# A change to a kernel

A Trainium2 kernel in raw Bass. Each change is traced through the code before it is run; then its result is given, and at the end why.

## The inputs

From the reference program:

~~~python
D_MODEL = 1024
BATCH = 1
SEQ = 256
DEPTH = 1
EPS = 1e-6
CONV_WIDTH = 4
N_BRANCHES = 3
GMLP_WIDTH = D_MODEL
GMLP_GROUPS = 8
GMLP_GROUP_DIM = GMLP_WIDTH // GMLP_GROUPS
GMLP_CHUNK = 128
LRU_WIDTH = D_MODEL
LRU_HEADS = 8
LRU_HEAD_DIM = LRU_WIDTH // LRU_HEADS
LRU_C = 8.0
SSD_WIDTH = D_MODEL
SSD_HEAD_DIM = 64
SSD_HEADS = SSD_WIDTH // SSD_HEAD_DIM
SSD_GROUPS = 4
SSD_HEADS_PER_GROUP = SSD_HEADS // SSD_GROUPS
SSD_STATE = 128
SSD_CHUNK = 128
SSD_CONV_DIM = SSD_WIDTH + 2 * SSD_GROUPS * SSD_STATE
MLP_HIDDEN = 4 * D_MODEL
GMLP_IN = 2 * GMLP_WIDTH
LRU_IN = 2 * LRU_WIDTH
SSD_IN = SSD_WIDTH + SSD_CONV_DIM + SSD_HEADS
GATE_IN = N_BRANCHES * D_MODEL
D_IN = GMLP_IN + LRU_IN + SSD_IN + GATE_IN
SPLIT_POINTS = (GMLP_IN,
                GMLP_IN + LRU_IN,
                GMLP_IN + LRU_IN + SSD_WIDTH,
                GMLP_IN + LRU_IN + SSD_WIDTH + SSD_CONV_DIM,
                GMLP_IN + LRU_IN + SSD_IN)
HEAD_DIM = 64
ATT_HEADS = 8
D_FF = 2816
def setup_inputs(seed=0):
    out = dict(first_inputs(seed))
    for name, value in second_inputs(seed + 1).items():
        if name != "x":
            out[name + "_2"] = value
    return out
def setup_inputs(seed=0):
    import zlib
    import numpy as np
    out = dict(_drawn_inputs(seed))
    spreads = {}
    factors = {'lru_b_r': 8.0,
     'lru_b_i': 6.653,
     'rwkv_w2_2': 2.798,
     'rwkv_k_k_2': 2.768,
     'rwkv_lnx_w_2': 3.679,
     'rwkv_lnx_b_2': 22.2,
     'ffn2_post_g_2': 3.543,
     'attn_out_g_2': 2.824,
     'rwkv_r_k_2': 2.892}
    for name, (base, spread) in spreads.items():
        noise = np.random.default_rng([zlib.crc32(name.encode()), seed]).standard_normal(out[name].shape)
        drawn = base * np.exp(spread * noise) if base else spread * noise
        out[name] = __import__('jax').numpy.asarray(drawn.astype(out[name].dtype))
    for name, factor in factors.items():
        out[name] = (out[name] * factor).astype(out[name].dtype)
    return out
~~~

## The kernel

This version passes the check below. Parts that the changes do not touch are left out, as marked.

~~~python
from contextlib import ExitStack
import numpy as np
import concourse.bass as bass
from concourse import mybir
F32 = mybir.dt.float32
F32R = mybir.dt.float32r
BF16 = mybir.dt.bfloat16
ALU = mybir.AluOpType
ACT = mybir.ActivationFunctionType
AX_X = mybir.AxisListType.X
P = 128
T = 256
# ... lines 13 to 17 left out
WRING = 6
# ... lines 19 to 24 left out
ATT_HEADS = 8
HD = 64
AB = 4
RC = 64
NRC = T // RC
# ... lines 30 to 49 left out
        self.name, self.dram, self.first, self.n = name, dram, first, n
        self.start, self.slot, self.operand, self.kt, self.lead = start, slot, operand, kt, lead
class Mixed:
    def __init__(self, name, operand, hidden, order):
        self.name, self.operand, self.hidden, self.order = name, operand, hidden, order
        self.tile, self.slot = {}, {}
# ... lines 56 to 61 left out
class Plan:
    def __init__(self):
        self.segs, self.mixed, self.tiles, self.rings, self.before = {}, {}, [], [], []
# ... lines 65 to 79 left out
    def seg(self, name, dram, first, n, operand, kt=KB, lead=0, by_token=False, order=None):
        self.segs[name] = Segment(name, dram, first, n, len(self.tiles), len(self.rings), operand, kt, lead)
# ... lines 82 to 85 left out
    def mix(self, name, operand, hidden, order, dram):
        m = self.mixed[name] = Mixed(name, operand, hidden, order)
        self.phase()
        for at_, (kind, j) in enumerate(order):
            m.tile[kind, j], m.slot[kind, j] = len(self.tiles), len(self.rings)
            source, index = dram(kind, j)
# ... lines 92 to 95 left out
    order = [("up", 0), ("up", 1)]
# ... lines 97 to 102 left out
    order = [(kind, j) for j in (0, 1) for kind in ("gate", "up")]
# ... lines 104 to 108 left out
def plan():
# ... lines 110 to 133 left out
    p.seg("out_2", "w_out_2", 0, 8, "y_mix", by_token=True)
# ... lines 135 to 143 left out
def stream_parts(p, i=0):
    return 4 * p + 2 * sum(q < p for q in RENEWED) + i + 2 * (p in RENEWED and i > 2)
def turned_parts(p, i=0):
    return 4 * p + sum(q < p for q in RENEWED) + i + (p in RENEWED)
# ... lines 148 to 164 left out
    def settle(self, back=0):
        self.eng.wait_ge(self.sem, self.n - back)
SMALL_EVENTS = (
# ... lines 168 to 171 left out
    "v_mm v_gelu v_mean v_sq v_var v_sqrt v_norm rs_turned gws mix_mm "
    "lru_conv ri_mm ri_sig gated_in lru_at lru_q lru_sqrt "
    "hid_t hid_hi acc_done tok_ev tok_sq tok_sd turned op_hi inv_h inv_wide mean_h h_root gains_in x_gained "
# ... lines 175 to 181 stand in the diff
def allocate(nc, ctx):
    k = Kit()
    k.nc = nc
    def sb(name, shape, dtype=F32):
        return ctx.enter_context(nc.sbuf_tensor(name, shape, dtype))
    raw_at = -(-nc.sbuf_base // 32) * 32
    k.raw = sb("raw_ring", [P, WRING, TILE])
    k.wlo = nc.alloc_sbuf_tensor_at("weight_lo", [P, WRING, TILE], F32R, offset=raw_at)
    k.whi = sb("weight_hi", [P, WRING, TILE], F32R)
# ... lines 191 to 209 left out
    k.arena = sb("arena", [P, arena_floats + 6 * KB * T])
# ... lines 211 to 216 left out
    k.slots = [ctx.enter_context(nc.psum_tensor(f"product{i}", [P, 512], F32)) for i in range(RING)]
# ... lines 218 to 224 left out
    k.landed = [ctx.enter_context(nc.semaphore(f"landed{i}")) for i in range(WRING)]
    k.s = {name: ctx.enter_context(nc.semaphore(name)) for name in SMALL_EVENTS}
    k.plan = plan()
    k.segs, k.mixed = k.plan.segs, k.plan.mixed
# ... lines 229 to 231 left out
    k.before = k.plan.before
# ... lines 233 to 236 left out
    uses = {g.operand: g.start + g.n for g in k.segs.values()}
# ... lines 238 to 240 left out
    uses["hn"] = k.segs["gate_b"].start + 8
    uses["hn_mix"] = k.segs["att_v"].start + 4
# ... lines 243 to 313 left out
    k.en = region(17952, 8)
    k.kd = region(20000, 8)
    k.cb, k.aq = (k.arena[:, tail + at_:tail + at_ + 4096].rearrange("p (d c b w t) -> p d c b w t", d=2, c=NRC, b=AB, w=2)
# ... lines 317 to 334 left out
    k.xs, k.sa, k.st = units(0), units(512), units(2048)
# ... lines 336 to 342 left out
class Small:
    def __init__(self, k):
# ... lines 345 to 360 left out
        self.sp = s[:, 328:368]
# ... lines 362 to 382 left out
        self.h_inv = s[:, 600:602]
        self.h_invs = s[:, 600:604]
        self.x_inv = s[:, 602:604]
        self.x_ss = s[:, 604:608]
        self.warm = s[:, 608:609]
def sync_program(k, sp, a, out):
    qk = k.segs["qk"]
    late = ((k.gws, "gmlp_w"), (k.bs, "gmlp_b"), (k.blk[:], "blk"), (k.stack[:], "stack"), (k.ident[:], "ident"),
            (k.tri[:], "tri"), (k.wdt[:], "w_dt"), (Small(k).dtb_alog, "dt_rows"))
    sp.dma_start(k.x[:, 0:4, :], a["x"][:, 0:4, :]).then_inc(k.s["x_in"], 16)
    for t, (dram, index, w) in enumerate(k.plan.tiles):
        slot = t % WRING
        if t == 1:
            sp.dma_start(k.x[:, 4:8, :], a["x"][:, 4:8, :]).then_inc(k.s["x_half"], 16)
        for what in range(2):
            if t == qk.start + 4 * what + 10:
                sp.wait_ge(k.s["evacuated"], qk.slot + 4 * what + 4)
                if what:
                    sp.wait_ge(k.s["bonus_in"], 1)
                x, swapped = k.by_sine[what], k.swapped[what]
                for to, from_ in ((0, 32), (32, 0), (64, 96), (96, 64)):
                    sp.dma_start(swapped[to:to + 32], x[from_:from_ + 32]).then_inc(k.s["k_swap" if what else "q_swap"], 16)
        if t >= WRING:
            sp.wait_ge(k.s["tiles_used"], t - WRING + 1)
# ... lines 407 to 413 stand in the diff
        sp.dma_start(out[:, m, cols], k.x_tok[:, m, cols]).then_inc(k.s["x_in"], 16)
    sp.wait_ge(k.s["x_in"], 96)
def gpsimd_program(k, pool):
    def low_parts(first, last):
        for t in range(first, last):
            slot, w = t % WRING, k.widths[t]
            pool.wait_ge(k.s["hi_ready"], t + 1)
            for part in (slice(0, w // 2), slice(w // 2, w)):
                last = k.nc.gpsimd.tensor_tensor(k.wlo[:, slot, part], k.raw[:, slot, part],
                                                 k.whi[:, slot, part].bitcast(F32), ALU.subtract)
            last.then_inc(k.s["lo_ready"], 1)
    before_rwkv = k.segs["out_2"].start
    pool.wait_ge(k.s["op_ready"], KB)
    low_parts(1, before_rwkv)
# ... lines 428 to 434 stand in the diff
        k.nc.gpsimd.tensor_tensor(b_, chunks(k.ia[:, 4 * d:4 * d + 4, :]), chunks(k.en[:, 4 * d:4 * d + 4, :]),
                                  ALU.mult).then_inc(k.s["cb_made"], 1)
    pool.wait_ge(k.s["rope_ev"], 3)
    def first_inverse(j):
        if j >= 2:
            pool.wait_ge(k.s["u_mm"], 10 * (j // 2 - 1) + 9 + j % 2)
        for d in (1, 0):
            rows = slice(HD * d, HD * d + HD)
            pool.wait_ge(k.s["z_ev"], 4 * j + 4 - 2 * d)
            k.nc.gpsimd.tensor_tensor(k.nt[j % 2][rows], k.z4[j][rows, d, :, :, 0, :].rearrange("p h b t -> p (h b) t"),
                                      k.stack[rows].unsqueeze(1).to_broadcast([HD, 8, RC]), ALU.add).then_inc(k.s["nt_in"], 1)
            pool.wait_ge(k.s["nt_in"], 2 * j + 2 - d)
# ... lines 447 to 449 left out
    pool.wait_ge(k.s["cb_made"], 2)
    first_inverse(0)
    first_inverse(1)
    ahead = before_rwkv + 5
    low_parts(before_rwkv, ahead)
    pool.wait_ge(k.s["lo_ready"], ahead)
    first_inverse(2)
    first_inverse(3)
    low_parts(ahead, k.total)
def block_product(k, ps, slot, op, b, blocks):
    n = slice(b * P, (b + 1) * P)
# ... lines 461 to 464 left out
def leading(k, pe, t0, n0, op, kt):
    pe.wait_ge(k.s["lo_ready"], t0 + LEAD)
    for b in range(kt):
        pe.wait_ge(k.s["op_ready"], op.base + b + 1)
        for i in range(LEAD):
            last = block_product(k, k.product[n0 + i][:, 0:T], (t0 + i) % WRING, op, b, kt)
            if b == kt - 1:
                last.then_inc(k.s["tiles_used"], 1)
def tile_product(k, pe, t, n, op, kt, first=False):
# ... lines 474 to 476 left out
    for b in range(kt):
        if first:
            pe.wait_ge(k.s["op_ready"], op.base + b + 1)
        last = block_product(k, k.product[n][:, 0:T], t % WRING, op, b, kt)
    last.then_inc(k.s["tiles_used"], 1)
def high_products(k, slot, op, ps, b):
    weights, mm = slice(b * P, (b + 1) * P), k.nc.tensor.matmul
# ... lines 484 to 511 left out
def dense(k, pe, name, after=None, ahead=None):
    seg = k.segs[name]
# ... lines 514 to 528 left out
def token_product(k, pe, t, op, j, n, order, ready=None):
    mm, slot, b = k.nc.tensor.matmul, t % WRING, j % KB
    pe.wait_ge(k.s["lo_ready"], t + 1)
    if ready is None:
        pe.wait_ge(k.s["op_ready"], op.base + j + 1)
    else:
        pe.wait_ge(k.s["y_inner"], ready)
    for m, half in order:
        tok = slice(m * P, (m + 1) * P)
        hi, lo = op.hi[:, b, tok], op.lo[:, b, tok]
        ps, cols = k.bank[2 * m + half][:], slice(512 * half, 512 * half + 512)
        mm(ps, hi, k.whi[:, slot, cols], start=j == 0, stop=False)
        mm(ps, lo, k.whi[:, slot, cols], start=False, stop=False)
        last = mm(ps, hi, k.wlo[:, slot, cols], start=False, stop=j == n - 1)
        if j == n - 1 and (m, half) != (1, 1):
            last.then_inc(k.s["acc_done"], 1)
    if order[-1] == (1, 1):
        last.then_inc(k.s["tiles_used"], 1)
# ... lines 547 to 577 left out
def tensor_program(k, pe):
# ... lines 579 to 611 left out
        slot = (seg.start + b) % WRING
# ... lines 613 to 628 left out
    for two in (BY_TOKENS[0:2], BY_TOKENS[2:4]):
# ... lines 630 to 639 left out
    def cb(ch):
# ... lines 641 to 694 left out
    dense(k, pe, "u", after=ssd_inputs, ahead=v_taken)
# ... lines 696 to 761 left out
        elif i in (3, 5):
# ... lines 763 to 771 left out
        mm(k.bank[2 + b % 2][:, T:512], k.wi[:, b, :], k.xb[:, b, :], start=True, stop=True).then_inc(s["ri_mm"], 1)
    dense(k, pe, "gate_a", after=recurrent_gates)
    dense(k, pe, "branch_a")
# ... lines 775 to 783 stand in the diff
            token_product(k, pe, seg.start + b, k.made[seg.operand], b, seg.n, order)
        last_rows(seg.start + seg.n - 2, k.made[seg.operand], seg.n, order)
# ... lines 786 to 793 left out
    def mixed(name, order, scale_behind=None):
        m = k.mixed[name]
        op, hid = k.made[m.operand], k.made[m.hidden]
        n = sum(kind == "down" for kind, _ in m.order)
        first = m.order[0]
        leading(k, pe, m.tile[first], m.slot[first], op, KB)
        for kind, j in m.order[LEAD:]:
            t, slot = m.tile[kind, j], m.slot[kind, j]
            if kind == "down":
                if j == 0:
                    pe.wait_ge(s["evacuated"], m.slot[first] + LEAD)
                if j < n - 2:
                    token_product(k, pe, t, hid, j, n, order)
# ... lines 807 to 818 left out
    turn_stream(k, pe, FFN1_P, k.segs["rwkv_in"].slot, True)
# ... lines 820 to 826 left out
    both_rows = (slice(0, HD), slice(HD, P))
    def by_head(out, lhs, rhs, start=True, stop=True):
        for rows in (slice(0, HD), slice(HD, P)):
            last = mm(out[rows], lhs[rows], rhs[rows], start=start, stop=stop)
        return last
    def behind_rwkv(i):
        if i == LEAD:
            stream_scale(True)
        if i == 6:
            pe.wait_ge(s["rope_in"], 48)
            pe.wait_ge(s["lora_in"], 1)
            pe.wait_ge(s["evacuated"], k.segs["rwkv_in"].slot + LEAD)
            lora(0, k.us[:, 12, :], 0, both_rows).then_inc(s["lora_mm"], 1)
        if i == 9:
            pe.wait_ge(s["lora_sig"], 8)
            pe.wait_ge(s["evacuated"], k.segs["rwkv_in"].slot + 2)
# ... lines 843 to 845 left out
    def behind_qk(i):
        if i == 0:
# ... lines 848 to 852 left out
            for ch in range(NCH):
                for b in range(AB):
                    last = mm(k.bank[0][:, 8 * ch + 2 * b:8 * ch + 2 * b + 2], k.kk_sq[:, b, ch * P:(ch + 1) * P],
                              k.blk[:, ::HD], start=True, stop=True)
            last.then_inc(s["kk_norm"], 1)
        if i == 2:
            pe.wait_ge(s["lora_in"], 2)
            lora(2, k.us[:, 14, :], 2, (slice(0, P),)).then_inc(s["lora_mm"], 1)
# ... lines 861 to 869 left out
        if i == 7:
# ... lines 871 to 875 left out
            last.then_inc(s["bonus_mm"], 1)
    dense(k, pe, "qk", after=behind_qk)
    def values_by_token(i):
        seg, op = k.segs["att_v"], k.made["hn_mix"]
        t = seg.start + i
        slot = t % WRING
        pe.wait_ge(s["lo_ready"], t + 1)
        if i == 0:
            pe.wait_ge(s["evacuated"], k.segs["qk"].slot + 6)
# ... lines 885 to 898 left out
    def scores(n):
        if n:
            pe.wait_ge(s["s_red"], 2 * n)
            pe.wait_ge(s["bc_ev"], 3)
# ... lines 903 to 912 left out
    def turned_probabilities(h):
        pe.wait_ge(s["s_exp"], h + 1)
        if h:
            pe.wait_ge(s["o_ev"], h)
# ... lines 917 to 931 left out
    def attention(p):
# ... lines 933 to 936 left out
        else:
            if h < ATT_HEADS:
# ... lines 939 to 942 left out
            if 2 <= h < ATT_HEADS + 2:
                weighted_values(h - 2)
    def attention_by_feature():
        pe.wait_ge(s["o_fin"], 1)
        pe.wait_ge(s["bc_ev"], 6)
        for b in range(AB):
            chunks = k.turn_bank[b // 2][:, (b % 2) * T:(b % 2 + 1) * T].rearrange("p (c t) -> p c t", c=NRC)
# ... lines 950 to 953 left out
    half = lambda n: slice(HD * n, HD * n + HD)
    chunk = lambda d, j: NRC - 1 - j if d else j
# ... lines 956 to 962 left out
    SPARE_BANKS = (k.bank[2], k.slots[1])
    def chunk_products(j, d, banks):
        c_ = chunk(d, j)
        for b in range(AB):
            for h in range(2):
                last = mm(banks[h][:, b * P:(b + 1) * P], k.cb[half(h), d, c_, b].rearrange("p w t -> p (w t)"),
                          k.aq[half(h), d, c_, b].rearrange("p w t -> p (w t)"), start=True, stop=True)
        last.then_inc(s["aq_mm"], 1)
    def keys_by_token(j, banks):
        for d in range(2):
            for b in range(AB):
                last = k.nc.tensor.transpose(banks[d][:, b * P:(b + 1) * P],
                                             k.cb[:, d, chunk(d, j), b].rearrange("p w t -> p (w t)"), k.ident[:])
        last.then_inc(s["bc_mm"], 1)
    def values_window(n):
        bank = k.slots[1]
        pe.wait_ge(s["bc_ev"], 4)
        if n:
            pe.wait_ge(s["v_tok_ev"], n)
# ... lines 982 to 989 left out
        last.then_inc(s["v_tok_mm"], 1)
# ... lines 991 to 994 left out
    def level_left(j, level):
        pe.wait_ge(s["t_ev"], nth(j, level, 5))
        if level == 1:
            pe.wait_ge(s["z_ev"], (8, 8, 12, 14)[j])
            pe.wait_ge(s["bc_ev"], 2)
        per_unit(LANES[j % 2][1], k.nt[j % 2], k.tc[j % 2]).then_inc(s["u_mm"], 1)
    def level_both(j, level):
        pe.wait_ge(s["u_ev"], nth(j, level, 5))
        if level == 1:
            pe.wait_ge(s["tt_first"], j + 1)
        else:
            pe.wait_ge(s["tt_ev"], nth(j, level - 1, 5))
        per_unit(LANES[j % 2][0], k.uc[j % 2], k.ttc[j]).then_inc(s["tt_mm"], 1)
    blocks = [0]
    def block_end(last):
        blocks[0] += 1
        last.then_inc(s["half_mm"], 1)
        return blocks[0]
    def product(bank, out, u, lhs, rows, rhs, start=False, stop=False):
        return mm(column(bank, u)[half(out)], lhs, rhs, start=start, stop=stop, skip_group_check=True)
    y_block = [0]
# ... lines 1016 to 1025 stand in the diff
                for d in range(2):
                    r = half(1 - d)
                    last = product(x, d, 4 * h + b, z[r, d, h, b, 0, :], r, values_of(j, d)[r, b, h, :],
                                   start=h + b == 0, stop=j == 0 and h == 1 and b == AB - 1)
        if j == 0:
            last.then_inc(s["x_mm"], 1)
        else:
            for b in range(AB):
                for d in range(2):
# ... lines 1035 to 1040 stand in the diff
                last = product(y, d, 4 * d + b, z[r, d, d, b, 1, :], r, values_of(j, d)[r, b, d, :], start=b == 0)
        y_block[0] = block_end(last)
        if j:
            pe.wait_ge(s["half_mm"], x_block)
            for b in range(AB):
                for d in range(2):
                    r = half(d)
                    last = product(x, d, 4 * d + b, aq[r, d, chunk(d, j), b, 0, :], r, st[r, 4 * d + b, :], stop=b == AB - 1)
            last.then_inc(s["x_mm"], 1)
        pe.wait_ge(s["half_mm"], y_block[0])
        for b in range(AB):
            for d in range(2):
                r = half(1 - d)
                last = product(y, 1 - d, 4 * d + b, z[r, d, 1 - d, b, 1, :], r, values_of(j, d)[r, b, 1 - d, :])
        if j:
            for d in range(2):
                for b in range(AB):
                    for h in range(2):
                        r = half(h)
                        last = product(y, h, 4 * d + b, aq[r, d, chunk(d, j), b, 1, :], r, st[r, 4 * d + b, :])
        y_block[0] = block_end(last)
    def solve(j):
        pe.wait_ge(s["x_ev"], j + 1)
        pe.wait_ge(s["tt_ev"], nth(j, 5, 5))
        per_unit(k.chain_bank, k.ttc[j], k.xs).then_inc(s["sa_mm"], 1)
    def to_state(j):
        pe.wait_ge(s["sa_ev"], j + 1)
        state, y, z, sa = k.chain_bank, k.y_bank, k.z4[j], k.sa
        if j + 1 < NRC:
            tok = k.tok[j]
            for b in range(AB):
                for d in range(2):
                    r = half(1 - d)
                    product(state, d, 4 * d + b, tok[r, d, b, d, :], r, values_of(j, d)[r, b, d, :], start=b == 0)
            for b in range(AB):
                for d in range(2):
                    r = half(d)
                    last = product(state, 1 - d, 4 * d + b, tok[r, d, b, 1 - d, :], r, sa[r, 4 * (1 - d) + b, :])
            s_block = block_end(last)
        pe.wait_ge(s["half_mm"], y_block[0])
        for b in range(AB):
            for d in range(2):
                r = half(d)
                last = product(y, 1 - d, 4 * d + b, z[r, d, 1 - d, b, 1, :], r, sa[r, 4 * (1 - d) + b, :])
        y_block[0] = block_end(last)
        if j + 1 < NRC:
            pe.wait_ge(s["half_mm"], s_block)
            for b in range(AB):
                for d in range(2):
                    r = half(1 - d)
                    product(state, 1 - d, 4 * d + b, tok[r, d, b, 1 - d, :], r, values_of(j, d)[r, b, 1 - d, :])
            for b in range(AB):
                for d in range(2):
                    r = half(d)
                    last = product(state, d, 4 * d + b, tok[r, d, b, d, :], r, sa[r, 4 * d + b, :], stop=b == AB - 1)
            last.then_inc(s["ss_mm"], 1)
        pe.wait_ge(s["half_mm"], y_block[0])
        for b in range(AB):
            for d in range(2):
                r = half(d)
                last = product(y, d, 4 * d + b, z[r, d, d, b, 1, :], r, sa[r, 4 * d + b, :], stop=b == AB - 1)
        last.then_inc(s["yy_mm"], 1)
    pe.wait_ge(s["evacuated"], k.segs["qk"].slot + 8)
    attention(0)
    pe.wait_ge(s["cbaq_made"], 3)
    pe.wait_ge(s["cb_made"], 1)
    chunk_products(0, 1, LANES[0])
    pe.wait_ge(s["cb_made"], 2)
    chunk_products(0, 0, LANES[1])
    pe.wait_ge(s["s_red"], 2)
    chunk_products(1, 1, SPARE_BANKS)
    attention(3)
    pe.wait_ge(s["z_ev"], 2)
    chunk_products(1, 0, LANES[0])
    pe.wait_ge(s["z_ev"], 4)
    keys_by_token(0, LANES[1])
    weighted_values(0)
# ... lines 1118 to 1129 stand in the diff
        level_left(0, level)
        level_left(1, level)
        attention(4 + 2 * level)
        if level < 5:
            values_window(level - 1)
        level_both(0, level)
        attention(5 + 2 * level)
        if level == 5:
            pe.wait_ge(s["s_red"], ATT_HEADS)
            pe.wait_ge(s["v_tok_ev"], 4)
            chunk_products(2, 1, SPARE_BANKS)
        level_both(1, level)
    pe.wait_ge(s["tt_ev"], nth(0, 5, 5))
    chunk_products(2, 0, LANES[0])
    attention(16)
    pe.wait_ge(s["tt_ev"], nth(1, 5, 5))
    chunk_products(3, 1, LANES[1])
    attention(17)
# ... lines 1148 to 1153 stand in the diff
    def half_row(n):
        if n == 0:
            pe.wait_ge(s["tt_ev"], nth(2, 5, 5))
# ... lines 1157 to 1160 left out
        token_product(k, pe, out_2.start + j, k.made["y_mix"], j, out_2.n, BY_TOKENS[2 * (n % 2):2 * (n % 2) + 2])
    def inner_tokens(j):
        token_product(k, pe, out_2.start + j, k.made["y_mix"], j, out_2.n, BY_TOKENS[0:2], j - AB + 1 + (j - AB + 1) % 2)
    def outer_tokens(j, half):
        token_product(k, pe, out_2.start + j, k.made["y_mix"], j, out_2.n, BY_TOKENS[2 + half:3 + half])
    def feature_major(n):
        pe.wait_ge(s["y_norm"], n + 1)
        for b in range(AB):
            for i, c_ in enumerate(((1, 2), (0, 3))[n]):
# ... lines 1170 to 1192 stand in the diff
    half_row(2)
    to_state(2)
    half_row(3)
    from_state(3)
    solve(3)
    half_row(4)
    feature_major(0)
    to_state(3)
# ... lines 1201 to 1207 left out
    for half in range(2):
        for j in range(AB, out_2.n):
# ... lines 1210 to 1212 left out
def vector_evacuate(k, v, name, write, first=0, last=None):
    seg = k.segs[name]
# ... lines 1215 to 1219 left out
def vector_to_scalar(k, v, name, first=0, last=None):
# ... lines 1221 to 1227 left out
def make_operand(k, v, steps, name, first, src, scalar=None):
# ... lines 1229 to 1262 left out
def gated_sum(k, v, steps, gate, first=False):
# ... lines 1264 to 1267 left out
            k.nc.vector.tensor_tensor(m, product, g, ALU.mult).then_inc(k.s["evacuated"], 1)
# ... lines 1269 to 1271 left out
            k.nc.vector.tensor_tensor(m, product, m, ALU.add).then_inc(k.s["evacuated"], 1)
    return write
def merged_sum(k, v, steps, gate):
    op = k.made["merged"]
    v.wait_ge(k.s["tiles_used"], op.free)
    def write(i, t, j, q, product):
# ... lines 1278 to 1282 left out
        by_chunk = lambda x: x.rearrange("p (c t) -> p c t", c=NRC)
# ... lines 1284 to 1292 left out
        v.sem_inc(k.s["evacuated"], 1)
        v.sem_inc(k.s["op_ready"], 1)
    return write
def vector_program(k, v):
    s, c, nv = k.s, Small(k), k.nc.vector
    st = Steps(v, s["step_v"])
# ... lines 1299 to 1331 left out
            k.nc.vector.tensor_tensor(o, product, k.rs[:], ALU.mult).then_inc(s["evacuated"], 1)
# ... lines 1333 to 1496 left out
    def halves(name, first, bank):
# ... lines 1498 to 1500 left out
        two = bank[:].rearrange("p (b t) -> p b t", b=2)
# ... lines 1502 to 1504 left out
        nv.tensor_tensor(lo, two, hi.bitcast(F32), ALU.subtract).then_inc(s["op_ready"], 2)
    def mixed_values(n):
        v.wait_ge(s["mix_mm"], n + 1)
        two, bank = slice(2 * n, 2 * n + 2), k.bank[n % 2]
# ... lines 1509 to 1533 left out
    def lru(half, step):
        blocks = [slice(4 * half + 2 * n, 4 * half + 2 * n + 2) for n in range(2)]
        banks = k.bank[2 * half:2 * half + 2]
# ... lines 1537 to 1668 left out
    def renew(p, row):
# ... lines 1670 to 1676 left out
        for i, (m, half) in enumerate(BY_TOKENS):
# ... lines 1678 to 1684 left out
            else:
# ... lines 1686 to 1688 left out
                weighted(1, slice(768, 1024)).then_inc(s["tok_ev"], 1)
# ... lines 1690 to 1709 left out
                nv.tensor_tensor(k.pre[:, ring, :], k.product[n][:, 0:T], k.rs[:], ALU.mult).then_inc(s["evacuated"], 1)
# ... lines 1711 to 1742 left out
            nv.tensor_tensor(o, product, k.rs[:], ALU.mult).then_inc(s["evacuated"], 1)
        return write
    first = k.segs["rwkv_in"].slot
# ... lines 1746 to 1780 left out
    def directed_keys(d):
        v.wait_ge(s["kd_in"], d + 1)
        shifted(15)
        d4 = slice(4 * d, 4 * d + 4)
        st.do(nv.tensor_tensor(k.kd[:, d4, :], k.kd[:, d4, :], k.us[:, 4:8, :], ALU.mult))
    def kk_and_a():
        st.settle()
        v.wait_ge(s["kk_norm"], 8)
        for d in range(2):
            for n in range(2):
                two = wide(k.ia[:, 4 * d + 2 * n:4 * d + 2 * n + 2, :])
                st.do(nv.scalar_tensor_tensor(two, two, -1.0, k.bank[n][:], ALU.mult, ALU.mult))
        st.settle()
        v.sem_inc(s["kka"], 1)
    def bonus():
        st.settle()
        st.do(nv.tensor_tensor(k.bonus[:], k.kd[:, 0:4, :], k.kd[:, 4:8, :], ALU.add))
# ... lines 1798 to 1802 left out
    def bonus_values():
        v.wait_ge(s["bonus_mm"], 1)
        v.wait_ge(s["k_swap"], 64)
        for n in range(2):
            nv.tensor_tensor(k.bv[:, 2 * n:2 * n + 2, :], k.bank[2 + n][:].rearrange("p (b t) -> p b t", b=2),
                             k.us[:, 8 + 2 * n:10 + 2 * n, :], ALU.mult).then_inc(s["bonus_ev"], 1)
    by_chunk = lambda x: x.rearrange("p b (c t) -> p b c t", c=NRC)
    of_block = lambda x, d, w: x[:, d, :, :, w, :].rearrange("p c b t -> p b c t")
    wt = sm[:, 176:208].rearrange("p (u j) -> p u j", u=8)
    def decayed_keys():
# ... lines 1813 to 1815 left out
        for d in range(2):
            for n in range(2):
                two = slice(4 * d + 2 * n, 4 * d + 2 * n + 2)
                last = nv.tensor_tensor(of_block(k.aq, d, 0)[:, 2 * n:2 * n + 2],
                                        by_chunk(k.bank[n][:].rearrange("p (b t) -> p b t", b=2)),
                                        by_chunk(k.lx[:, two, :]), ALU.mult)
        last.then_inc(s["kk_norm"], 1)
    def decayed_queries():
        v.wait_ge(s["decay_exp"], 3)
        for d in range(2):
            st.do(nv.tensor_tensor(of_block(k.aq, d, 1), by_chunk(k.us[:, 0:4, :]),
                                   by_chunk(k.lc[:, 4 * d:4 * d + 4, :]), ALU.mult))
        v.wait_ge(s["wt_made"], 2)
# ... lines 1829 to 1840 stand in the diff
        st.do(nv.tensor_tensor(k.qk[:, i, :], product, k.pre[:, 0, :], ALU.mult))
        nv.tensor_tensor(k.by_sine[what][:, b, :], product, k.pre[:, 1, :], ALU.mult).then_inc(s["evacuated"], 1)
    def rope(what, first, n):
        blocks = slice(first, first + n)
# ... lines 1845 to 1851 left out
    for i, b in enumerate(RWKV_ORDER):
        seg = k.segs["rwkv_in"]
# ... lines 1854 to 1866 left out
    for i in range(12):
        if i < 8:
            vector_evacuate(k, v, "qk", rotated_in_part, i, i + 1)
        if i == 1:
            norm_columns()
# ... lines 1872 to 1877 stand in the diff
            bonus()
        elif i == 5:
            kk_applied()
            kk_and_a()
# ... lines 1882 to 1893 stand in the diff
        v.wait_ge(s["s_mm"], h + 1)
        if h >= 2:
            v.wait_ge(s["p_tr"], h - 1)
        for it in range(NCH):
            row = slice(it * T, it * T + T)
            last = nv.tensor_tensor_reduce(k.att_s[:, h % 2, row], k.score_banks[h % 2][:, row], k.att_mask[:, it, :],
                                           -(HD ** -0.5), HIGHEST, ALU.add, ALU.min,
                                           sm[:, 80 + 2 * h + it:81 + 2 * h + it])
        last.then_inc(s["s_red"], 1)
    def attention_out(h):
# ... lines 1904 to 1908 left out
        nv.tensor_tensor(k.att_o[:, :, h * 64:(h + 1) * 64], k.prob_bank[:, 0:P].rearrange("p (i q) -> p i q", i=2),
                         den.unsqueeze(2).to_broadcast([P, 2, 64]), ALU.mult).then_inc(s["o_ev"], 1)
    def attention(p):
        h = p // 2
        if h < ATT_HEADS:
            attention_scores(h)
        if 2 <= h < ATT_HEADS + 2:
            attention_out(h - 2)
    squares = k.att_p.rearrange("p a b -> p (a b)")
    def attention_squares():
        v.wait_ge(s["o_ev"], ATT_HEADS)
# ... lines 1920 to 1930 left out
    def attention_lows():
        op = k.made["y_mix"]
        for b in range(AB):
            v.wait_ge(s["y_att_ev"], 2 * (b // 2) + 2)
# ... lines 1935 to 1940 left out
    SPARE_BANKS = (k.bank[2], k.slots[1])
    flat = lambda x: x.rearrange("p u t -> p (u t)")
    def chunk_products(j, d, banks):
        v.wait_ge(s["aq_mm"], 2 * j + 2 - d)
        for h in range(2):
            nv.tensor_tensor(k.z4[j][:, d, h].rearrange("p b w t -> p b (w t)"), banks[h][:].rearrange("p (b n) -> p b n", b=AB),
                             k.edges[:, d:d + 1, :].to_broadcast([P, AB, P]), ALU.mult).then_inc(s["z_ev"], 1)
    def first_turned(j):
        v.wait_ge(s["tt_first"], j + 1)
        nv.transpose(flat(k.tc[j % 2]), flat(k.ttc[j])).then_inc(s["t_ev"], 1)
    def nth(j, level, levels):
        return 2 * levels * (j // 2) + 2 * (level - 1) + j % 2 + 1
    def level_left(j, level):
        v.wait_ge(s["u_mm"], nth(j, level, 5))
        nv.tensor_tensor(k.uc[j % 2], units(LANES[j % 2][1]), k.levels[:, level:level + 1, :].to_broadcast([P, 8, RC]),
                         ALU.mult).then_inc(s["u_ev"], 1)
# ... lines 1957 to 1959 left out
    def new_state(j):
        v.wait_ge(s["ss_mm"], j + 1)
        w = wt[:, :, j].unsqueeze(2).to_broadcast([P, 8, RC])
        if j:
            st.do(nv.tensor_tensor(k.st, units(k.chain_bank), k.st, ALU.add))
            st.settle()
            nv.tensor_tensor(k.st, k.st, w, ALU.mult).then_inc(s["ss_ev"], 1)
        else:
            nv.tensor_tensor(k.st, units(k.chain_bank), w, ALU.mult).then_inc(s["ss_ev"], 1)
    def outputs(j):
        v.wait_ge(s["yy_mm"], j + 1)
        y = by_way(units(k.y_bank))
        o = (k.ytok[:, 0:4:3], k.ytok[:, 1:3], k.ytok[:, 2:0:-1], k.ytok[:, 3::-3])[j]
        if j < NRC // 2:
            nv.tensor_copy(o, y).then_inc(s["y_taken"], 1)
        else:
            v.wait_ge(s["y_taken"], NRC // 2)
            nv.tensor_tensor(o, y, o, ALU.add).then_inc(s["y_taken"], 1)
    def y_norm(n, stage):
# ... lines 1979 to 1983 left out
        if stage == 0:
            st.do(nv.tensor_reduce(mean, y, AX_X, ALU.add))
            st.settle()
            st.do(nv.tensor_scalar(mean, mean, 1.0 / HD, None, ALU.mult))
# ... lines 1988 to 2008 left out
    def rwkv_outputs(n, b, between=None):
        op, two = k.made["y_mix"], slice(b, b + 2)
        mine = lambda x: (x[:, :, RC:3 * RC].rearrange("p b (c t) -> p b c t", c=2) if n == 0 else
                          x.rearrange("p b (c t) -> p b c t", c=NRC)[:, :, 0:4:3, :])
# ... lines 2013 to 2015 left out
        st.do(nv.tensor_tensor(y, y, mine(k.gout[:, two, :]), ALU.mult))
        st.settle()
        st.do(nv.tensor_tensor(y, y, mine(k.bv[:, two, :]), ALU.add))
# ... lines 2019 to 2029 left out
    chunk_products(0, 1, LANES[0])
    chunk_products(0, 0, LANES[1])
    chunk_products(1, 1, SPARE_BANKS)
# ... lines 2033 to 2042 stand in the diff
    for level in range(2, 6):
        level_left(0, level)
        level_left(1, level)
        attention(4 + 2 * level)
        if level < 5:
            turned(0, level)
            turned(1, level)
    chunk_products(2, 1, SPARE_BANKS)
# ... lines 2051 to 2068 stand in the diff
        if level == 1:
            attention_squares()
        elif level == 2:
# ... lines 2072 to 2079 stand in the diff
    v.wait_ge(s["y_taken"], 3)
    for stage in range(4):
        y_norm(0, stage)
    rwkv_outputs(0, 0)
    outputs(3)
    v.wait_ge(s["y_taken"], 4)
# ... lines 2086 to 2096 left out
    ffn("ffn2")
    renew(FFN2_P, k.gain_rows[3])
def high_part(k, act, t):
    t += WRING - 1
# ... lines 2101 to 2106 stand in the diff
    last = seg.n if last is None else last
    for i, j, q in tiles(last - first):
        high_part(k, act, seg.start + first + i)
# ... lines 2110 to 2124 left out
def scalar_program(k, act, a):
    s, c, na = k.s, Small(k), k.nc.scalar
    st = Steps(act, s["step_a"])
# ... lines 2128 to 2136 left out
    def first_high(t):
        act.wait_ge(k.landed[t], 16)
        f(k.whi[:, t, :], k.raw[:, t, :], ACT.Copy).then_inc(s["hi_ready"], 1)
# ... lines 2140 to 2143 left out
    act.wait_ge(k.landed[0], 16)
    f(k.whi[:, 0, 0:512], k.raw[:, 0, 0:512], ACT.Copy).then_inc(s["first_hi"], 1)
    f(k.whi[:, 0, 512:1024], k.raw[:, 0, 512:1024], ACT.Copy).then_inc(s["hi_ready"], 1)
# ... lines 2147 to 2155 left out
    for t in range(3, WRING - 1):
# ... lines 2157 to 2168 left out
    def silu(p):
        act.wait_ge(s["conv_done"], p + 1)
        two = slice(2 * p, 2 * p + 2)
        f(k.xc[:, two, :], k.xc[:, two, :], ACT.Silu).then_inc(s["ssd_silu"], 1)
# ... lines 2173 to 2186 left out
    def v_gelu(i):
# ... lines 2188 to 2190 left out
        else:
            act.wait_ge(s["tiles_used"], k.segs["v"].start + KB)
# ... lines 2193 to 2258 left out
    act.wait_ge(s["evacuated"], k.segs["u"].slot + 8)
    u_gelu(7)(7, 0, 0)
    gt_gelu = lambda n: scalar_function(k, act, "gt", ACT.Gelu_apprx_tanh, k.gt, None, n)
    for i in range(2):
        act.wait_ge(s["evacuated"], k.segs["gt"].slot + i + 1)
# ... lines 2264 to 2266 left out
    def lru_taps(n):
        if n >= 2:
            act.wait_ge(s["lru_conv"], n - 1)
        act.wait_ge(s["evacuated"], k.segs["xb"].slot + 8)
# ... lines 2271 to 2447 left out
    first = k.segs["rwkv_in"].slot
# ... lines 2449 to 2488 left out
    for i in range(12):
# ... lines 2490 to 2493 left out
        if i == 0:
            act.wait_ge(s["l_ex"], 1)
            f(k.en, k.lc, ACT.Exp, scale=rate).then_inc(s["decay_exp"], 1)
# ... lines 2497 to 2504 left out
        elif i == 2:
            act.wait_ge(s["kk_norm"], 5)
            f(k.kk_wide.rearrange("p n (h q) -> p (n h) q", q=HD),
              sm[:, 240:256].unsqueeze(2).to_broadcast([P, 16, HD]), ACT.Copy).then_inc(s["kk_norm"], 1)
# ... lines 2509 to 2515 left out
        elif i == 4:
# ... lines 2517 to 2519 left out
            for d, at_end in ((0, RC - 1), (1, 0)):
                ends = k.lc[:, 4 * d:4 * d + 4, :].rearrange("p b (c t) -> p b c t", c=NRC)[:, :, :, at_end]
                f(wt[:, 4 * d:4 * d + 4, :], ends[:, :, ::-1] if d else ends, ACT.Copy).then_inc(s["wt_made"], 1)
    values = k.segs["att_v"]
# ... lines 2524 to 2543 left out
    def attention(p):
        h = p // 2
        if p % 2:
            if 1 <= h <= ATT_HEADS:
                probabilities(h - 1)
        elif h < ATT_HEADS:
            attention_exp(h)
    def attention_root():
        act.wait_ge(s["o_sq"], 1)
        f(sm[:, 144:160], sm[:, 128:144], ACT.Sqrt, bias=k.eps[:, 0:1], scale=1.0 / HD).then_inc(s["o_sqrt"], 1)
    def attention_highs():
        op = k.made["y_mix"]
        act.wait_ge(s["o_tr"], 1)
        for b in range(AB):
            f(op.hi[:, b, :], k.turn_bank[b // 2][:, (b % 2) * T:(b % 2 + 1) * T], ACT.Copy,
              scale=col(k, "attn_out_g_2", b)).then_inc(s["y_att_ev"], 1)
    def y_root(n):
        c0 = 256 + 32 * n
        act.wait_ge(s["y_sq"], n + 1)
        f(sm[:, c0 + 16:c0 + 24], sm[:, c0 + 8:c0 + 16], ACT.Sqrt, bias=k.eps[:, 1:2],
          scale=1.0 / HD).then_inc(s["y_sqrt"], 1)
# ... lines 2565 to 2570 left out
    def keys_by_token(j, banks):
        act.wait_ge(s["bc_mm"], j + 1)
        for d in range(2):
            f(k.tok[j][:, d].rearrange("p b h n -> p (b h n)"), banks[d][:], ACT.Copy).then_inc(s["bc_ev"], 1)
    def values_window(n):
        act.wait_ge(s["v_tok_mm"], n + 1)
        f(k.vtok[n].rearrange("p b h v -> p (b h v)"), k.slots[1][:], ACT.Copy).then_inc(s["v_tok_ev"], 1)
    def right_side(j):
        act.wait_ge(s["x_mm"], j + 1)
        f(k.xs, units(k.chain_bank), ACT.Copy).then_inc(s["x_ev"], 1)
    def solution(j):
        act.wait_ge(s["sa_mm"], j + 1)
        f(k.sa, units(k.chain_bank), ACT.Copy).then_inc(s["sa_ev"], 1)
# ... lines 2584 to 2595 left out
    for level in range(2, 6):
        attention(4 + 2 * level)
        if level < 5:
            values_window(level - 1)
        inverse(0, level)
# ... lines 2601 to 2608 stand in the diff
            ahead[level]()
        inverse(2, level)
        inverse(3, level)
        if level in behind:
            behind[level]()
    scalar_segment(k, act, "out_2", None, 0, 1)
    right_side(2)
    solution(2)
    scalar_segment(k, act, "out_2", None, 1, 2)
    right_side(3)
    y_root(0)
    solution(3)
    scalar_segment(k, act, "out_2", None, 2, 3)
    act.wait_ge(s["y_taken"], 2)
    act.dma_start(k.arena[:, 12336:12336 + 2 * D], a["gain_rows"][:, 2 * D:4 * D]).then_inc(s["gains_in"], 16)
    y_root(1)
    scalar_segment(k, act, "out_2", None, 3, KB - AFTER)
    sums_norm(MIX_P, k.segs["out_2"].start + KB, 1.0, k.eps[:, 0:1])
    highs_of_turned(MIX_P, "hn_ffn2", lambda b: col(k, "ffn2_pre_g_2", b),
                    lambda: scalar_segment(k, act, "out_2", None, KB - AFTER, KB - AFTER + 1))
    scalar_segment(k, act, "out_2", None, KB - AFTER + 1, KB - AFTER + 2)
    stream_norm(MIX_P)
    scalar_segment(k, act, "out_2", None, KB - AFTER + 2, KB)
    ffn("ffn2")
    sums_norm(FFN2_P, end_of("ffn2"), 4.0, c.eps4)
def second_constants():
    p, t = np.arange(P), np.arange(T)
    half = HD // 2
    inv = (np.float32(10000.0) ** (-np.arange(0, HD, 2, dtype=np.float32) / np.float32(HD))).astype(np.float32)
    ang = (t.astype(np.float32)[None, :] * inv[p % half][:, None]).astype(np.float32)
    sign = np.where(p % HD < half, 1.0, -1.0).astype(np.float32)[:, None]
    i, j = t[:, None], t[None, :]
    count = sum(((i - j) % d == 0) & (np.abs(i - j) <= w // 2) for w, d in ((128, 1), (512, 4), (2048, 16)))
# ... lines 2642 to 2645 left out
        before = (s < r) if d == 0 else (s > r)
# ... lines 2647 to 2649 left out
    masks = np.concatenate(edges + [np.concatenate(two, axis=0) for two in zip(*levels)], axis=1).astype(np.float32)
    return {
        "rope_cos": np.cos(ang), "rope_sin": np.sin(ang) * sign,
        "att_mask": logs.reshape(NCH, P, T).transpose(1, 0, 2) * HD ** 0.5,
# ... lines 2654 to 2657 left out
def build_program(nc, a, out):
    with ExitStack() as ctx:
# ... lines 2660 to 2662 left out
        def _(sp):
            sync_program(k, sp, a, out)
# ... lines 2665 to 2742 left out
~~~

## The check

Each version is built for the chip and then run in the instruction-level simulator with its race detector on. The run must end, and the outputs must be finite and agree with the reference within bounds. A version can fail by a data race, a semaphore race, a deadlock, NaN or inf, wrong values, a read of memory that it has not written, or a refusal by the build. The simulator fills memory that was never written with NaN and refuses most reads of bytes that still belong to an earlier tile.

## Change 1, to the kernel above

~~~diff
--- before.py
+++ after.py
@@ -175,7 +175,7 @@
     "rope_in att_in masks_in padded us_in lora_in lora_mm lora_sig g_ev kk_norm kd_in "
     "l_ex decay_exp r_scaled wt_made bonus_in bonus_mm q_swap k_swap rope_ev "
     "vt_mm vt_ev s_mm s_red s_exp p_tr p_ev o_mm o_ev o_sq o_sqrt o_fin o_tr "
-    "v_tok_mm v_tok_ev kka cb_made cbaq_made y_att_ev aq_mm z_ev nt_in bc_mm bc_ev half_mm "
+    "v_tok_mm v_tok_ev kka cb_made cbaq_made y_att_ev half_landed aq_mm z_ev nt_in bc_mm bc_ev half_mm "
     "tt_first u_mm u_ev t_ev tt_mm tt_ev bonus_ev y_taken "
     "x_mm x_ev sa_mm sa_ev yy_mm ss_mm ss_ev y_sq y_sqrt y_norm y_fm y_inner"
 ).split()
@@ -407,7 +407,13 @@
         if WRING < t <= WRING + len(late):
             dst, name = late[t - WRING - 1]
             sp.dma_start(dst, a[name]).then_inc(k.s["late_in"], 16)
-        sp.dma_start(k.raw[:, slot, 0:w], a[dram][index, :, 0:w]).then_inc(k.landed[slot], 16)
+        late_half = t - k.segs["out_2"].start - WRING
+        if late_half in (0, 1):
+            sp.dma_start(k.raw[0:HD, slot, 0:w], a[dram][index, 0:HD, 0:w]).then_inc(k.s["half_landed"], 16)
+            sp.wait_ge(k.s["sa_mm"], NRC // 2 + 1 + late_half)
+            sp.dma_start(k.raw[HD:P, slot, 0:w], a[dram][index, HD:P, 0:w]).then_inc(k.landed[slot], 16)
+        else:
+            sp.dma_start(k.raw[:, slot, 0:w], a[dram][index, :, 0:w]).then_inc(k.landed[slot], 16)
     for i, (m, half) in enumerate(BY_TOKENS):
         cols = slice(512 * half, 512 * half + 512)
         sp.wait_ge(k.s["tok_ev"], stream_parts(FFN2_P, i + 1))
@@ -428,7 +434,6 @@
     pool.wait_ge(k.s["kka"], 1)
     pool.wait_ge(k.s["decay_exp"], 1)
     pool.wait_ge(k.s["bonus_mm"], 1)
-    pool.wait_ge(k.s["cbaq_made"], 1)
     chunks = lambda x: x.rearrange("p b (c t) -> p b c t", c=NRC)
     for d in (1, 0):
         b_ = k.cb[:, d, :, :, d, :].rearrange("p c b t -> p b c t")
@@ -775,9 +780,9 @@
     dense(k, pe, "gate_b")
     dense(k, pe, "branch_b")
     def last_rows(t, op, n, order):
-        for two in (order[0:2], order[2:4]):
+        for banks in (order[0:2], order[2:3], order[3:4]):
             for i in range(2):
-                token_product(k, pe, t + i, op, n - 2 + i, n, two)
+                token_product(k, pe, t + i, op, n - 2 + i, n, banks)
     def token_major(name, order):
         seg = k.segs[name]
         for b in range(seg.n - 2):
@@ -1016,10 +1021,8 @@
     def from_state(j):
         if j:
             pe.wait_ge(s["ss_ev"], j)
-            pe.wait_ge(s["y_taken"], j)
         else:
             pe.wait_ge(s["s_red"], ATT_HEADS)
-            pe.wait_ge(s["o_ev"], ATT_HEADS)
         x, y, z, aq, st = k.chain_bank, k.y_bank, k.z4[j], k.aq, k.st
         for h in range(2):
             for b in range(AB):
@@ -1035,6 +1038,10 @@
                     h, r = 1 - d, half(1 - d)
                     last = product(x, d, 4 * h + b, aq[r, d, chunk(d, j), b, 0, :], r, st[r, 4 * d + b, :])
             x_block = block_end(last)
+        if j:
+            pe.wait_ge(s["y_taken"], j)
+        else:
+            pe.wait_ge(s["o_ev"], ATT_HEADS)
         for b in range(AB):
             for d in range(2):
                 r = half(1 - d)
@@ -1118,12 +1125,12 @@
     pe.wait_ge(s["z_ev"], 6)
     keys_by_token(1, SPARE_BANKS)
     attention(5)
+    level_left(0, 1)
     scores(1)
-    level_left(0, 1)
     values_window(0)
+    level_both(0, 1)
     attention(6)
     level_left(1, 1)
-    level_both(0, 1)
     attention(7)
     level_both(1, 1)
     for level in range(2, 6):
@@ -1148,6 +1155,8 @@
     pe.wait_ge(s["z_ev"], 10)
     chunk_products(3, 0, SPARE_BANKS)
     attention(18)
+    level_left(2, 1)
+    from_state(0)
     pe.wait_ge(s["z_ev"], 16)
     keys_by_token(2, SPARE_BANKS)
     out_2 = k.segs["out_2"]
@@ -1170,23 +1179,23 @@
                 last = by_head(k.slots[n][:, b * P + i * RC:b * P + (i + 1) * RC], k.ytok[:, c_, b, :], k.stack[:])
         last.then_inc(s["y_fm"], 1)
     for level in range(1, 6):
-        level_left(2, level)
+        if level > 1:
+            level_left(2, level)
         level_left(3, level)
         if level == 1:
-            from_state(0)
+            solve(0)
         elif level == 2:
-            solve(0)
+            to_state(0)
         elif level == 3:
-            to_state(0)
+            from_state(1)
         elif level == 4:
-            from_state(1)
+            solve(1)
             attention_by_feature()
         else:
-            solve(1)
+            to_state(1)
         level_both(2, level)
         level_both(3, level)
     half_row(0)
-    to_state(1)
     half_row(1)
     from_state(2)
     solve(2)
@@ -1829,12 +1838,13 @@
         v.wait_ge(s["kk_norm"], 9)
         st.settle()
         v.sem_inc(s["cbaq_made"], 1)
-    def grown_keys():
+    def grown_keys(d):
         v.wait_ge(s["decay_exp"], 1)
-        for d in range(2):
-            four = slice(4 * d, 4 * d + 4)
-            nv.tensor_tensor(of_block(k.cb, d, 1 - d), by_chunk(k.kd[:, four, :]), by_chunk(k.en[:, four, :]),
-                             ALU.mult).then_inc(s["cbaq_made"], 1)
+        if d:
+            v.wait_ge(s["bonus_mm"], 1)
+        four = slice(4 * d, 4 * d + 4)
+        nv.tensor_tensor(of_block(k.cb, d, 1 - d), by_chunk(k.kd[:, four, :]), by_chunk(k.en[:, four, :]),
+                         ALU.mult).then_inc(s["cbaq_made"], 1)
     bc = lambda x, n: x.unsqueeze(1).to_broadcast([P, n, x.shape[-1]])
     def rotated_in_part(i, t, j, q, product):
         what, b = i // 4, i % 4
@@ -1872,6 +1882,7 @@
             kk_floor()
             directed_keys(0)
         elif i == 2:
+            grown_keys(0)
             kk_inverse()
             directed_keys(1)
         elif i == 3:
@@ -1882,12 +1893,11 @@
         elif i == 7:
             decayed_keys()
             decayed_queries()
-        elif i == 8:
-            bonus_values()
         elif i == 9:
             rope(0, 0, 4)
+            grown_keys(1)
+            bonus_values()
             rope(1, 0, 2)
-            grown_keys()
     rope(1, 2, 2)
     v.wait_ge(s["att_in"], 16)
     def attention_scores(h):
@@ -2033,10 +2043,10 @@
     chunk_products(1, 0, LANES[0])
     attention_out(0)
     first_turned(0)
+    level_left(0, 1)
     attention_scores(2)
-    level_left(0, 1)
+    first_turned(1)
     attention(6)
-    first_turned(1)
     level_left(1, 1)
     turned(0, 1)
     turned(1, 1)
@@ -2051,18 +2061,21 @@
     chunk_products(2, 0, LANES[0])
     attention(16)
     chunk_products(3, 1, LANES[1])
+    first_turned(2)
+    chunk_products(3, 0, SPARE_BANKS)
     attention(18)
-    chunk_products(3, 0, SPARE_BANKS)
-    first_turned(2)
-    first_turned(3)
     for level in range(1, 6):
         level_left(2, level)
+        if level == 1:
+            first_turned(3)
         level_left(3, level)
-        if level == 3:
+        if level == 2:
             new_state(0)
             outputs(0)
         elif level == 5:
             attention_lows()
+            new_state(1)
+            outputs(1)
         if level < 5:
             turned(2, level)
             turned(3, level)
@@ -2072,8 +2085,6 @@
             attention_sums()
         elif level == 3:
             attention_norm()
-    new_state(1)
-    outputs(1)
     gains()
     new_state(2)
     outputs(2)
@@ -2101,6 +2112,9 @@
     if t < k.total:
         slot, w = t % WRING, k.widths[t]
         act.wait_ge(k.landed[slot], 16 * (t // WRING + 1))
+        late_half = t - k.segs["out_2"].start - WRING
+        if late_half in (0, 1):
+            act.wait_ge(k.s["half_landed"], 16 * (late_half + 1))
         k.nc.scalar.activation(k.whi[:, slot, 0:w], k.raw[:, slot, 0:w], ACT.Copy).then_inc(k.s["hi_ready"], 1)
 def scalar_segment(k, act, name, work=None, first=0, last=None):
     seg = k.segs[name]
@@ -2601,8 +2615,9 @@
         attention(5 + 2 * level)
         inverse(1, level)
     attention(17)
+    right_side(0)
     keys_by_token(2, (k.bank[2], k.slots[1]))
-    ahead = {1: lambda: right_side(0), 2: lambda: solution(0), 4: lambda: right_side(1), 5: lambda: solution(1)}
+    ahead = {1: lambda: solution(0), 3: lambda: right_side(1), 4: lambda: solution(1)}
     behind = {2: attention_root, 4: attention_highs}
     for level in range(1, 6):
         if level in ahead:
~~~

### Trace

1. Hunks in order.
 - SMALL_EVENTS: new semaphore `half_landed`.
 - sync: tiles `out_2.start + 6` and `+ 7` are loaded as two 64-partition DMAs. The first increments `half_landed`; the second waits on `sa_mm` and increments `landed[slot]`.
 - gpsimd: `cbaq_made` ≥ 1 is removed before the two `k.cb` writes.
 - `last_rows`: bank groups go from 2+2 to 2+1+1.
 - `from_state`: the `y_taken` and `o_ev` waits move behind the x block.
 - PE order: `level_left(0, 1)`, `level_both(0, 1)`, `level_left(2, 1)`, `from_state(0)`, `solve` and `to_state` are issued earlier.
 - vector: `grown_keys(d)` is split to i == 2 and i == 9; `bonus_values`, `first_turned`, `new_state` and `outputs` move.
 - `high_part`: extra wait on `half_landed`.
 - scalar: `right_side(0)` and the `ahead` table move.

2. Sync progress. `out_2` has 8 tiles and WRING is 6, so `late_half` 0 and 1 are its last two tiles. Tile +6 first needs `tiles_used` ≥ out_2.start+1, then `sa_mm` ≥ 2+1+0 = 3. Tile +7 needs `tiles_used` ≥ out_2.start+2, then `sa_mm` ≥ 4. `sa_mm` reaches 3 at `solve(2)` and 4 at `solve(3)`. Can Activation block these? `scalar_segment(..., 1, 2)` calls `high_part(start+1)`, which adds WRING-1 = 5 and so is tile +6. It stands after `right_side(2)` and `solution(2)`. Tile +7 is handled by segment (2, 3), after `solution(3)`. PE's `half_row` calls up to that point use early tiles. No cycle arises.

3. Bytes of those tiles. The two DMAs cover partitions 0:64 and 64:128. Both follow the slot's `tiles_used` wait. Activation waits for `landed[slot]` and `half_landed` before it reads all 128 partitions.

4. Does `half_landed` ≥ 16 really mean tile +6's lower half? Both lower-half DMAs add 16 to this one semaphore. The value 16 could be made of increments from both if the +7 DMA is issued before the +6 DMA is known to be complete. SP never waits for `half_landed`. Between the two it waits for `sa_mm` ≥ 3 and `tiles_used` ≥ out_2.start+2.

5. Do those waits sit behind Activation's wait? `sa_mm` = 3 comes from `solve(2)`, which waits on `x_ev` 3 from `right_side(2)`, before segment (1, 2). The second tile of `out_2` is released by a `half_row` near `to_state(2)`. The printed sequence is `half_row(2)`, `to_state(2)`, `half_row(3)`. `to_state(2)` needs `sa_ev` ≥ 3, from `solution(2)`, again before segment (1, 2). `token_product` for tile +1 needs only its `lo_ready` and `op_ready`. Nothing makes PE wait for tile +6's high part. So the second +16 may be in flight before Activation has passed `wait_ge(half_landed, 16)`.

6. Could the shared SP queue order them? The Trainium skill's page "DMA: Bandwidth & Descriptors" says that completion is not FIFO per issuing engine, and that two in-flight DMAs on one semaphore let an early wait pass through the later one's partial increments. It asks for one semaphore per in-flight slot. `landed[i]` follows that; `half_landed` does not. The wait for `landed[slot]` counts only the DMA of partitions 64:128. If it does not also show that the lower half has landed, the wait for 16 can be met by different increments, and `raw[0:64]` of tile +6 may be read stale. That would be a semaphore race on printed lines.

7. `last_rows`: for n = 8 the order is now banks [0:2] for tiles 6 and 7, then [2:3] for both, then [3:4] for both. `acc_done` still rises once per non-(1, 1) bank. `tiles_used` rises only in the call whose last entry is (1, 1), once for each of the two tiles. The `start` and `stop` flags depend on j only. Closed.

8. `from_state`: the x block writes `k.chain_bank`, while the moved waits guard `k.y_bank`. They stand ahead of the first y product. `ss_ev` ≥ j still guards the chain bank's reuse. For j = 0, `s_red` ≥ 8 remains ahead of x. Closed for the printed lines.

9. `solve(0)` at level 1: `right_side(0)` is now issued before the level loop and `solution(0)` at level 1. `to_state(0)` at level 2 matches vector's `new_state(0)` and `outputs(0)` at level 2. `from_state(1)` at level 3 matches `right_side(1)`; `solve(1)` at level 4 matches `solution(1)`; `to_state(1)` at level 5 matches vector's level 5. The counts line up. PE's level 5 `level_both(2, 5)` follows `to_state(1)`, which waits on nothing behind it.

10. The gpsimd wait: value 1 could now be reached by `grown_keys(0)`, so it would no longer mean `decayed_queries`. Pool writes the way-d part of `cb`, vector the 1-d part, so they are disjoint. PE still asks for `cbaq_made` ≥ 3 and `cb_made`. What shared the `cb` bytes earlier is in left-out lines.

11. `grown_keys(0)` at i == 2 reads `k.kd[:, 0:4]`, written at i == 1 by the last `st.do` of `directed_keys(0)`. Is a completion wait between them? `rotated_in_part` prints none, and `grown_keys` waits only for `decay_exp`. `bonus()` opens with `st.settle()` before reading `kd`. The vector page of the skill says that same-engine program order does not make a read after a write safe, though one intervening op removed the stale read in its measurement. Two evacuation ops intervene here. Five lines of `vector_evacuate` are left out. This is a second suspicion, a data race, less complete on the page than step 6.

12. Vector order at level 1: `first_turned(2)` precedes `chunk_products(3, 0, SPARE_BANKS)`, and PE's `level_left(2, 1)` follows `chunk_products(3, 0)`. `t_ev` increments keep the order 2 then 3. Closed.

13. Ranking: no hang shows. That both increments of the shared `half_landed` can be in flight together is established wholly from printed lines, and a race on it is likely. The `kd` read would be met earlier but depends on unseen lines. The forecast is that the semaphore check reports `half_landed`, with a data race as the alternative.

Verdict before the run: it fails with a semaphore race (chance of passing: 14 in 100).

### Result

The version failed with a data race.

~~~text
RaceCondition: Single-core race (core 0)
READ(arena) without proper synchronization with prior op WRITE(arena) which is DVE instruction #673, but this READ is only synchronized with DVE instructions through #666.
Prior Instruction I-5254 : DVE TensorTensor wait:S[evacuated]>=187 out=[dt.float32@arena_set+20000:[[34880, 128], [1, 1024]]] in=[dt.float32@arena_set+20000:[[34880, 128], [1, 1024]], dt.float32@arena_set+1024:[[34880, 128], [1, 1024]]] op=AluOpType.mult  update:S[step_v]++1
Current Instruction I-5259 : DVE TensorTensor wait:S[decay_exp]>=1 out=[dt.float32@arena_set+26752:[[34880, 128], [128, 4], [512, 4], [1, 64]]] in=[dt.float32@arena_set+20000:[[34880, 128], [1, 1024]], dt.float32@arena_set+17952:[[34880, 128], [1, 1024]]] op=AluOpType.mult  update:S[cbaq_made]++1
~~~

## Trying a fix

Step 11 found it: I-5254 (DVE #673) is the `directed_keys(0)` product into `k.kd` at +20000; I-5259 is `grown_keys(0)` reading it, synchronized only through #666. `st.settle()` in `grown_keys` covers both ways. Steps 4 to 6's separate `half_landed` suspicion is met by an SP wait.

~~~diff
--- before.py
+++ after.py
@@ -412,4 +412,5 @@
             sp.dma_start(k.raw[0:HD, slot, 0:w], a[dram][index, 0:HD, 0:w]).then_inc(k.s["half_landed"], 16)
             sp.wait_ge(k.s["sa_mm"], NRC // 2 + 1 + late_half)
+            sp.wait_ge(k.s["half_landed"], 16 * (late_half + 1))
             sp.dma_start(k.raw[HD:P, slot, 0:w], a[dram][index, HD:P, 0:w]).then_inc(k.landed[slot], 16)
         else:
@@ -1840,4 +1841,5 @@
         v.sem_inc(s["cbaq_made"], 1)
     def grown_keys(d):
+        st.settle()
         v.wait_ge(s["decay_exp"], 1)
         if d:
~~~

The settle waits for every counted vector step, so the `kd` product has completed before the read. SP now sees the first `half_landed` 16 before it can issue the next lower half, so Activation's count cannot mix two tiles. Both waits rest on work already issued, and no semaphore is added. The main risk is a fault hidden so far, most likely over the early `cb` writes, whose earlier users stand in left-out lines. Chance of passing: 69 in 100.

The patched version passed the check.

The run confirms that the patched version passes; it was not run on a chip. The settle cures the `kd` read. For way 1 the `kd` read does not need it, since `bonus()` already settled that product. The SP wait orders the two lower halves, but no run tested it alone. Each upper half is now issued only after its lower half has landed, and the second such wait is not needed.

## Why change 1 failed

The deciding rule is on the skill's Vector engine page: Vector program order does not make a same-engine read after a write safe. `decay_exp` comes from Activation and says nothing about `k.kd`. Before the change, `grown_keys` ran at i == 9, behind the `st.settle()` calls of `bonus()` and `kk_and_a()`.

Harm on a chip is unclear: the page's one intervening op removed the stale read in a measurement, which is no guarantee.

The trace in hindsight. Step 11 found the exact pair. Step 13 ranked it second: "The `kd` read would be met earlier but depends on unseen lines." That dependence was real: five lines of `vector_evacuate` are left out and could have held a wait, and the run shows that they hold none that covers the product. What failed is the forecast of `half_landed` as the report, and with it the verdict of a semaphore race, though step 13 conceded that the `kd` read comes first.

Steps 4 to 6 hold only this far: nothing printed orders the second tile's increments after Activation's wait for 16, or after the increments which that wait counts; they leave open whether the `landed[slot]` wait ahead of it already shows that the lower half has landed. Step 6's "on printed lines" and step 13's "established wholly from printed lines" claim too much, because four lines of `half_row`, whose product releases the second tile, are left out. Whether the checker would have reported it was not run, because the first run stopped earlier. In the patched version SP waits for the first 16 before it issues the second lower half, so those increments come after the ones counted.

To carry over. When a Vector read is moved earlier, list the `st.settle()` calls between its producer's `st.do` and its old place, and check that one of them, or another wait that covers the producer's completion, stands between the producer and the new place. Intervening ops on the same engine are no substitute for a completion wait. Two DMAs that can be in flight together should not share a completion semaphore, unless every wait is for the total of both or the second is issued only after a wait for the first.
